# A change to a kernel

A Trainium2 kernel in raw Bass. Each change is traced through the code before it is run; then its result is given, and at the end why.

## The inputs

From the reference program:

~~~python
D_MODEL = 1024
BATCH = 1
SEQ = 256
DEPTH = 2
N_MIXERS = 2
N_MOBA = (DEPTH + 1) // 2
N_GDN = DEPTH // 2
MOBA_HEAD_DIM = 128
MOBA_HEADS = D_MODEL // MOBA_HEAD_DIM
MOBA_WIDTH = MOBA_HEADS * MOBA_HEAD_DIM
MOBA_BLOCK = 256
MOBA_TOP_K = 3
MOBA_Q_CHUNK = 64
MOBA_IN = 4 * MOBA_WIDTH
GDN_HEAD_DIM = 128
GDN_HEADS = D_MODEL // GDN_HEAD_DIM
GDN_WIDTH = GDN_HEADS * GDN_HEAD_DIM
GDN_CONV = 4
GDN_CHUNK = 64
GDN_IN = 4 * GDN_WIDTH + 2 * GDN_HEADS
DEEPNORM_ALPHA = (2.0 * DEPTH) ** 0.25
DEEPNORM_BETA = (8.0 * DEPTH) ** -0.25
LN_EPS = 1e-5
RMS_EPS = 1e-6
L2_EPS = 1e-6
ADA_INIT_SCALE = 0.1
NEG = -1e30
DEPTH_2 = 1
F32 = jnp.float32
EPS = 1e-6
MEM_LEN = 256
GRID_W = 64
CONV_W = 3
ML_HEADS = 4
ML_HEAD_DIM = 128
ML_WIDTH = ML_HEADS * ML_HEAD_DIM
ML_CHUNK = 64
NA_HEADS = 8
NA_HEAD_DIM = 64
NA_WIDTH = NA_HEADS * NA_HEAD_DIM
NA_WIN_ROWS_MAX = 8
NA_WIN_COLS = 16
XA_HEADS = 4
XA_HEAD_DIM = 128
XA_WIDTH = XA_HEADS * XA_HEAD_DIM
N_BRANCHES = 3
D_FF = 2816
def setup_inputs(seed=0):
    out = dict(first_inputs(seed))
    for name, value in second_inputs(seed + 1).items():
        if name != "x":
            out[name + "_2"] = value
    return out
def setup_inputs(seed=0):
    import zlib
    import numpy as np
    out = dict(_drawn_inputs(seed))
    spreads = {}
    factors = {'ln_g': 3.083,
     'gdn_norm_w': 25.836,
     'b_ml_igate_2': 64.0,
     'b_ml_conv_2': 21.582,
     'ml_norm_g_2': 19.131,
     'na_rpb_2': 28.637,
     'mem_norm_g_2': 8.0,
     'b_merge_gate_2': 8.0,
     'b_ffn_conv_2': 20.674,
     'ln_b': 4.091,
     'ffn_norm_g_2': 5.72}
    for name, (base, spread) in spreads.items():
        noise = np.random.default_rng([zlib.crc32(name.encode()), seed]).standard_normal(out[name].shape)
        drawn = base * np.exp(spread * noise) if base else spread * noise
        out[name] = __import__('jax').numpy.asarray(drawn.astype(out[name].dtype))
    for name, factor in factors.items():
        out[name] = (out[name] * factor).astype(out[name].dtype)
    return out
~~~

## The kernel

This version passes the check below. Parts that the changes do not touch are left out, as marked.

~~~python
from contextlib import ExitStack
import numpy as np
import concourse.bass as bass
from concourse import mybir
F32 = mybir.dt.float32
F32R = mybir.dt.float32r
ALU = mybir.AluOpType
ACT = mybir.ActivationFunctionType
X = mybir.AxisListType.X
P = 128
D = 1024
KT = D // P
S = 256
NEG = -1e30
DEPTH = 2
ALPHA = (2.0 * DEPTH) ** 0.25
LN_EPS = 1e-5
EPS = 1e-6
FF = 2816
FT = FF // P
UNIT = 8
GROUP = 4
PAIR = 2
RAW = 4
ADA = 48
LEVELS = 7
STAGES = [("moba_in", 32), ("moba_out", 8), ("gdn_in", 32), ("gdn_out", 8),
          ("mem_kv", 8), ("w_in", 32), ("merge", 24), ("branch", 12), ("w_out", 8), ("ffn_up", 44),
          ("ffn_down", 24)]
FIRST = {}
_n = 0
for _name, _count in STAGES:
    FIRST[_name] = _n
    _n += _count
UNITS = _n
LOADED = {n: 16 + f + (32 if f else 0) for n, f in FIRST.items()}
STRIDE = {n: 8 if n == "moba_in" else 4 for n in FIRST}
COUNT = dict(STAGES)
# ... lines 39 to 42 left out
PCOL = {}
# ... lines 44 to 49 left out
CCOL = {}
# ... lines 51 to 59 left out
        _program(nc, io, ctx)
def _program(nc, io, ctx):
# ... lines 62 to 71 stand in the diff
        ("_exp",): [("moba", 16), ("na", 16), ("xa", 8)],
        ("_high",): [("na", 8), ("xa", 4)],
        ("_turned", "_natural"): [("moba_v", 4), ("mem_v", 2), ("ml_v", 2), ("na_v", 2)],
        ("_hi", "_lo"): [(f"in{n}", KT) for n in range(6)] + [("in6m", 4), ("in7", KT), ("in8", KT), ("in9", FT)],
# ... lines 76 to 84 left out
    def sem(name):
        name = shared.get(name, name)
        if name not in sems:
            sems[name] = ctx.enter_context(nc.semaphore(name))
        return sems[name]
    def after(name, n):
        return sem(name), n + start.get(name, 0)
    raw = sb("raw", [P, RAW, PAIR * UNIT * P])
    w_hi = sb("w_hi", [P, GROUP, UNIT * P], F32R)
    w_lo = sb("w_lo", [P, GROUP, UNIT * P], F32R)
    in_hi = sb("in_hi", [P, FT, S], F32R)
    in_lo = sb("in_lo", [P, FT, S], F32R)
    x_t = sb("x_t", [P, KT, S])
    proj = sb("proj", [P, 32, S])
    params = sb("params", [P, NPARAM])
    consts = sb("consts", [P, NCONST])
    gdn_wg = sb("gdn_wg", [P, KT, 16])
    ml_wg = sb("ml_wg", [P, KT, 2 * ML_ROWS])
# ... lines 103 to 108 stand in the diff
    mcol = sb("mcol", [P, 2, 2, ML_ROWS])
    small = sb("small", [P, 2, 16])
    work = sb("work", [P, 5 * 1024])
    memkv = sb("memkv", [P, 8, S])
    mem_vnat = sb("mem_vnat", [P, 2, 4 * P])
    ps = ctx.enter_context(nc.psum_tensor("ps", [P, 8, 512], F32))
# ... lines 115 to 118 left out
    sq = area(0, KT, S)
    h_t = area(2048, KT, S)
# ... lines 121 to 124 left out
    bias = [area(4096, 2, S), area(4608, 2, S)]
# ... lines 126 to 140 left out
    ones = consts[:, CCOL["fw"]:CCOL["fw"] + P]
    def param(name, k=0, n=1, rows_=P):
        return params[0:rows_, PCOL[name] + k:PCOL[name] + k + n]
# ... lines 144 to 146 left out
    def half(bank, k):
        return ps[:, bank, k * S:(k + 1) * S]
    def flat(t):
        return t.rearrange("p a b -> p (a b)")
    loaded, hi_done, lo_done, unit_done, taken = (sem(n) for n in
        ("pair_loaded", "unit_hi", "unit_lo", "unit_multiplied", "bank_taken"))
    def all_taken(name, n=None):
        return GROUP + FIRST[name] + (COUNT[name] if n is None else n)
    block = ctx.enter_context(nc.Block())
    @block.sync
    def _(sp):
        sp.dma_start(params[:], io["params"]).then_inc(sem("params_in"), 16)
        sp.dma_start(consts[:], io["consts"]).then_inc(sem("consts_in"), 16)
        sp.dma_start(x_t[:], io["x_t"]).then_inc(sem("x_in"), 16)
        sp.dma_start(gdn_wg[:], io["gdn_wg"]).then_inc(sem("gate_w_in"), 16)
        sp.dma_start(ml_wg[:], io["ml_wg"]).then_inc(sem("gate_w_in"), 16)
        def load(g, src, i=None):
# ... lines 164 to 181 left out
        with sp.Fori(0, 8) as i:
            for c in range(RAW):
                src, first = (io["moba_in"], c) if c < 2 else (io["ada"], 6 + c)
                load(8 + c, src[bass.ds(i * 2 + first, 1)].rearrange("a p n -> (a p) n"), i)
        for name, units in STAGES[1:]:
# ... lines 187 to 190 left out
            done = head + (pairs - head) // RAW * RAW
# ... lines 192 to 195 left out
        sp.wait_ge(*after("final_done", KT))
        sp.dma_start(io["out"], proj[:, 0:KT, :]).then_inc(sem("out_stored"), 16)
# ... lines 198 to 215 stand in the diff
                for m, (b, k) in enumerate(blocks):
# ... lines 217 to 219 left out
        def sum_tiles(out, src, ready, name, tiles=KT):
            for k in range(tiles):
                pe.wait_ge(*after(ready, k + 1))
                mm = pe.matmul(out, ones, src[:, k, :], start=(k == 0), stop=(k == tiles - 1))
            mm.then_inc(sem(name), 1)
        def transposes(src, tiles, banks, name, per_bank=2):
            for t in range(tiles):
                bank = banks[(t // 2) % len(banks)]
# ... lines 228 to 263 left out
        def add_partitions(chunks, name):
            for c in range(chunks):
                for n in range(KT):
                    mm = pe.matmul(ps[:, 7, c * KT + n:c * KT + n + 1], acc[:, c, n * P:(n + 1) * P], ones[:, 0:1],
                                   start=True, stop=True)
            mm.then_inc(sem(name), 1)
# ... lines 270 to 277 stand in the diff
        transposes(proj[:, 16:24, :], 8, (4, 5, 6), "moba_v")
        pe.wait_ge(*after("moba_v_natural", 4))
# ... lines 280 to 299 stand in the diff
                mm = pe.transpose(ps[:, 6, (2 * n + c) * 8:(2 * n + c) * 8 + 8], rows[0:8, r, c * P:(c + 1) * P],
                                  ident[0:8, 0:8])
        mm.then_inc(sem("gdn_cols"), 1)
        for t in range(16):
# ... lines 304 to 306 left out
            pe.matmul(half(t % 4, 0), ones, gsq[:, t % 4, :], start=True, stop=True).then_inc(sem("gdn_sum"), 1)
# ... lines 308 to 346 left out
                        mm.then_inc(sem("gdn_p"), 1)
# ... lines 348 to 351 left out
                    mm.then_inc(sem("gdn_p"), 1)
# ... lines 353 to 398 left out
        for h in range(8):
            pe.wait_ge(*after("gdn_osq", h + 1))
# ... lines 401 to 414 stand in the diff
                               start=(k == 0), stop=(k == KT - 1))
# ... lines 416 to 422 stand in the diff
        for n in range(2):
# ... lines 424 to 457 left out
        for h in range(4):
            pe.wait_ge(*after("ml_hsq", h + 1))
            pe.matmul(half(h, 0), ones, gsq[:, h, :], start=True, stop=True).then_inc(sem("ml_hsum"), 1)
# ... lines 461 to 466 left out
        pe.wait_ge(*after("na_out", 8))
# ... lines 468 to 474 stand in the diff
        first = FIRST["branch"]
        for i in range(3):
            for u in range(GROUP):
                n = first + GROUP * i + u
                pe.wait_ge(lo_done, LOADED["branch"] + GROUP * i + u + 1)
                pe.wait_ge(taken, n + 1)
# ... lines 481 to 492 stand in the diff
                pe.wait_ge(lo_done, i * 12 + (LOADED["ffn_down"] + u + 1))
# ... lines 494 to 501 stand in the diff
        def link(ins):
            act_in[0] += 1
            ins.then_inc(sem("act_chain"), 1)
            act.wait_ge(*after("act_chain", act_in[0]))
        def high_part(r, u, i=None, stride=0):
            c = slice((r % PAIR) * UNIT * P, (r % PAIR + 1) * UNIT * P)
            if i is None:
                act.wait_ge(loaded, r // PAIR + 1)
                src = raw[:, (r // PAIR) % RAW, c]
            else:
                act.wait_ge(loaded, i * (stride // PAIR) + (r // PAIR + 1))
                slot = (i * (stride // PAIR) + r // PAIR) % RAW
                src = raw[:, bass.ds(slot, 1), c].rearrange("p a b -> p (a b)")
            act.copy(w_hi[:, u, :], src).then_inc(hi_done, 1)
        def high(name, n):
            if FIRST[name] + n >= GROUP:
                act.wait_ge(unit_done, FIRST[name] + n - GROUP + 1)
            high_part(LOADED[name] + n, n % GROUP)
        def project(name, evac, first_group=0, groups=None):
            first = FIRST[name]
            groups = COUNT[name] // GROUP if groups is None else groups
            with act.Fori(first_group, first_group + groups) as i:
                for u in range(GROUP):
                    act.wait_ge(unit_done, i * GROUP + (first + u + 1))
                    evac(i, u)
                    high_part(LOADED[name] + STRIDE[name] + u, u, i, STRIDE[name])
        def plain(dst):
            def evac(i, u):
                act.copy(dst[:, bass.ds(i * GROUP + u, 1), :], ps[:, u:u + 1, 0:S]).then_inc(taken, 1)
            return evac
        def split(tag, tiles, src, ready, ready_at, base=0):
# ... lines 533 to 543 stand in the diff
                           ).then_inc(sem(f"{tag}_root"), 1)
        def eps_col(eps):
            return small[:, 1, 15:16] if eps == LN_EPS else small[:, 1, 14:15]
        def gdn_root(act, t):
            act.wait_ge(*after("gdn_sum", t + 1))
# ... lines 549 to 558 stand in the diff
        act.wait_ge(*after("params_in", 16))
        act.activation(cs[:], param("c", 0, 8), ACT.Silu).then_inc(sem("cs_ready"), 1)
        act.wait_ge(*after("cs_ready", 1))
        for n in range(GROUP):
            high("moba_in", n)
# ... lines 564 to 571 left out
        def attention(name, heads, finish):
            for h in range(heads + 1):
                if h < heads:
                    act.wait_ge(*after(f"{name}_max", h + 1))
                    for qt in range(2):
                        act.activation(lg[h % 2][:, qt, :], lg[h % 2][:, qt, :], ACT.Exp,
                                       bias=small[:, 0, 4 * (h % 2) + qt:4 * (h % 2) + qt + 1],
# ... lines 579 to 582 left out
                if h < heads:
# ... lines 584 to 586 left out
                    act.copy(flat(pt), ps[:, 6, :]).then_inc(sem(f"{name}_pt"), 1)
        act.wait_ge(taken, all_taken("moba_in"))
        act.activation(proj[:, 24:32, :], proj[:, 24:32, :], ACT.Silu).then_inc(sem("moba_z"), 1)
        natural("moba_v", 8, (4, 5, 6), vnat)
        def moba_finish(h):
# ... lines 592 to 612 stand in the diff
        act.wait_ge(*after("gdn_z", 1))
        link(act.activation(rows[0:8, 1, :], rows[0:8, 0, :], ACT.Abs))
        link(act.activation(rows[0:8, 1, :], rows[0:8, 1, :], ACT.Exp, scale=-1.0))
        act.activation(rows[0:8, 1, :], rows[0:8, 1, :], ACT.Ln, bias=1.0).then_inc(sem("gdn_ln"), 1)
        def evac_conv(i, u):
            act.wait_ge(*after("conv_free", i * GROUP + (u + 1)))
# ... lines 619 to 624 stand in the diff
        act.wait_ge(*after("conv_free", GROUP + 24))
# ... lines 626 to 629 left out
        act.copy(gcol[:].rearrange("p a b c -> p (a b c)"), ps[:, 6, 0:32]).then_inc(sem("gdn_col_done"), 1)
        for t in range(16):
# ... lines 632 to 634 left out
            act.activation(gsq[:, t % 4, :], proj[:, t, :], ACT.Square).then_inc(sem("gdn_sq"), 1)
# ... lines 636 to 641 left out
        for sg in range(2):
# ... lines 643 to 666 left out
            act.copy(flat(u0), ps[:, 6, :]).then_inc(sem("gdn_u0s"), 1)
            act.wait_ge(*after("gdn_w", sg + 1))
            act.mul(flat(wn), ps[:, 7, :], -1.0).then_inc(sem("gdn_ws"), 1)
            for q in range(2):
                act.wait_ge(*after("gdn_ot", 2 * sg + q + 1))
                act.copy(flat(proj[:, 4 * sg + 2 * q:4 * sg + 2 * q + 2, :]), ps[:, 2 + q, :]).then_inc(sem("gdn_o"), 1)
        for h in range(8):
# ... lines 674 to 676 left out
            act.activation(gsq[:, h % 4, :], proj[:, h, :], ACT.Square).then_inc(sem("gdn_osq"), 1)
            if h >= 3:
# ... lines 679 to 697 stand in the diff
        link(act.activation(rows[:, 2, :], rows[:, 2, :], ACT.Exp, scale=-1.0))
        act.activation(rows[:, 2, :], rows[:, 2, :], ACT.Ln, bias=1.0).then_inc(sem("ml_ln"), 1)
        project("w_in", plain(proj))
        act.wait_ge(taken, all_taken("w_in"))
# ... lines 702 to 727 left out
        def high_of(name, base, h, rows_):
# ... lines 729 to 731 left out
            act.copy(in_hi[p0:p0 + rows_, base + t, :], ps[p0:p0 + rows_, 7, 0:S]).then_inc(sem(f"{name}_high"), 1)
# ... lines 733 to 735 left out
        def evac_gate(i, u):
            act.activation(proj[:, bass.ds(i * GROUP + u, 1), :], ps[:, u:u + 1, 0:S], ACT.Sigmoid,
                           bias=params[:, bass.ds(i * GROUP + (PCOL["merge_b"] + u), 1)]).then_inc(taken, 1)
        act.wait_ge(*after("in6m_lo", 4))
        project("merge", evac_gate)
        act.wait_ge(taken, all_taken("merge"))
# ... lines 742 to 749 stand in the diff
        with act.Fori(0, COUNT["ffn_up"] // GROUP) as i:
            for m in range(2):
                act.wait_ge(unit_done, i * GROUP + (first + 2 * m + 1))
                act.wait_ge(*after("ffn_pair_free", i * 2 + (m + 1)))
                act.copy(cin[m][:, 1:1 + S], ps[:, 2 * m, 0:S]).then_inc(taken, 1)
                act.wait_ge(unit_done, i * GROUP + (first + 2 * m + 2))
                act.copy(fbuf[m][:, 1, :], ps[:, 2 * m + 1, 0:S]).then_inc(taken, 1)
                for u in (2 * m, 2 * m + 1):
                    high_part(LOADED["ffn_up"] + GROUP + u, u, i, GROUP)
# ... lines 759 to 773 stand in the diff
        count = [0]
        def link(ins):
            count[0] += 1
            ins.then_inc(sem("dve_chain"), 1)
            dve.wait_ge(*after("dve_chain", count[0]))
# ... lines 779 to 786 left out
        def low(name, n):
            dve.wait_ge(hi_done, FIRST[name] + n + 1)
            low_part(unit_at(LOADED[name] + n), n % GROUP)
# ... lines 790 to 792 left out
        def project(name, before=None, first_group=0, groups=None):
            groups = COUNT[name] // GROUP if groups is None else groups
            with dve.Fori(first_group, first_group + groups) as i:
                for u in range(GROUP):
                    if before:
                        before(i, u)
                    low_in_loop(name, i, u)
        def split(tag, tiles, src, base=0):
            for k in range(tiles):
                dve.wait_ge(*after(f"{tag}_hi", k + 1))
                dve.tensor_tensor(in_lo[:, base + k, :], src(k), in_hi[:, base + k, :].bitcast(F32), ALU.subtract
                                  ).then_inc(sem(f"{tag}_lo"), 1)
        def h_tile(k):
            return h_t[:, k, :]
# ... lines 807 to 825 left out
        def modulation(at, chunks, name):
# ... lines 827 to 830 left out
            scale = flat_mod[:, one_plus:one_plus + KT]
            link(dve.tensor_scalar(scale, scale, 1.0, None, ALU.add))
        modulation(0, 2, "mod_first")
        dve.wait_ge(*after("x_in", 16))
        for k in range(KT):
# ... lines 836 to 842 stand in the diff
                r = LOADED["moba_in"] + GROUP + u
                dve.wait_ge(loaded, i * (8 // PAIR) + (r // PAIR + 1))
                dve.wait_ge(lo_done, i * 8 + r)
                a = acc[:, bass.ds(i // 2, 1), :].rearrange("p a b -> p (a b)")
                dve.scalar_tensor_tensor(a, unit_at(r, i, 8), cs[:, bass.ds((i % 2) * GROUP + u, 1)], a,
                                         ALU.mult, ALU.add).then_inc(lo_done, 1)
            for u in range(GROUP):
# ... lines 850 to 855 stand in the diff
                    dve.wait_ge(*after(f"{name}_scores", h + 1))
# ... lines 857 to 865 left out
                    for qt in range(2):
                        ins = dve.tensor_scalar(lg[h % 2][:, qt, :], lg[h % 2][:, qt, :], a[:, qt:qt + 1], None, ALU.mult)
# ... lines 868 to 876 left out
        def moba_logits(h):
            for qt in range(2):
                ins = dve.scalar_tensor_tensor(lg[h % 2][:, qt, :], half(4 + h % 2, qt), float(P) ** -0.5,
                                               strip("neg", qt), ALU.mult, ALU.add)
            ins.then_inc(sem("moba_logits"), 1)
        def moba_finish(h):
# ... lines 883 to 885 left out
            dve.tensor_tensor(gated[h % 2], half(7, 0), proj[:, 24 + h, :], ALU.mult).then_inc(sem("moba_out"), 1)
            dve.wait_ge(*after("in1_hi", h + 1))
            dve.tensor_tensor(in_lo[:, h, :], gated[h % 2], in_hi[:, h, :].bitcast(F32), ALU.subtract
# ... lines 889 to 920 stand in the diff
        dve.tensor_scalar(rows[0:8, 0, :], ps[0:8, 6, 0:S], param("dt_bias", 0, 1, 8), None, ALU.add
                          ).then_inc(sem("gdn_z"), 1)
        dve.wait_ge(*after("gdn_ln", 1))
        link(dve.scalar_tensor_tensor(rows[0:8, 0, :], rows[0:8, 0, :], 0.0, rows[0:8, 1, :], ALU.max, ALU.add))
        dve.wait_ge(*after("gdn_a", 1))
        link(dve.tensor_scalar(rows[0:8, 0, :], rows[0:8, 0, :], gexp[0:8, 2, 0:1], -1.0, ALU.mult, ALU.mult))
        for c in range(2):
            ins = dve.tensor_tensor_scan(rows[0:8, 2, c * P:(c + 1) * P], rows[0:8, 4, c * P:(c + 1) * P],
                                         rows[0:8, 0, c * P:(c + 1) * P], 0.0, ALU.add, ALU.add)
        ins.then_inc(sem("gdn_rows"), 1)
        def conv(i, u):
            first = FIRST["gdn_in"]
# ... lines 933 to 999 left out
        for h in range(8):
            dve.wait_ge(*after("gdn_rms", h + 1))
            link(dve.reciprocal(rb[:, h % 4, :], rb[:, h % 4, :]))
# ... lines 1003 to 1016 stand in the diff
        dve.tensor_scalar(rows[:, 1, :], ps[0:ML_ROWS, 7, 0:S], param("b_fg", 0, 1, ML_ROWS), None, ALU.add
                          ).then_inc(sem("ml_pre"), 1)
        dve.wait_ge(*after("ml_ln", 1))
        link(dve.scalar_tensor_tensor(rows[:, 1, :], rows[:, 1, :], 0.0, rows[:, 2, :], ALU.min, ALU.subtract))
# ... lines 1021 to 1090 left out
        first = FIRST["branch"]
        for n in range(COUNT["branch"]):
# ... lines 1093 to 1095 left out
            gate = proj[:, 8 * b + 2 * u:8 * b + 2 * u + 2, :]
            dst = h_t[:, 2 * u:2 * u + 2, :]
            if b == 0:
                ins = dve.tensor_tensor(dst, gate, out, ALU.mult)
            else:
                ins = dve.tensor_tensor(gate, gate, out, ALU.mult)
            ins.then_inc(taken, 1)
            if b:
                dve.wait_ge(taken, all_taken("branch", n + 1))
                ins = dve.tensor_tensor(dst, dst, gate, ALU.add).then_inc(sem("merged"), 1)
            else:
# ... lines 1107 to 1118 stand in the diff
            dve.memset(cin[m][:, 1 + S:2 + S], 0.0).then_inc(sem("edges"), 1)
        dve.wait_ge(*after("edges", GROUP + 4))
        dve.sem_inc(sem("ffn_pair_free"), 2)
        first = FIRST["ffn_up"]
        with dve.Fori(0, COUNT["ffn_up"] // GROUP) as i:
            for m in range(2):
                dve.wait_ge(taken, i * GROUP + (GROUP + first + 2 * m + 1))
# ... lines 1126 to 1133 left out
                for u in (2 * m, 2 * m + 1):
                    low_in_loop("ffn_up", i, u)
                dve.wait_ge(*after("ffn_gelu", i * 2 + (m + 1)))
                dve.wait_ge(taken, i * GROUP + (GROUP + first + 2 * m + 2))
                dve.tensor_tensor(proj[:, bass.ds(i * 2 + m, 1), :], fbuf[m][:, 0:1, :], fbuf[m][:, 1:2, :], ALU.mult
# ... lines 1139 to 1155 stand in the diff
                g = 2 * sg + p
                for m in range(2):
                    pool.wait_ge(*after("gdn_qe", 2 * g + m + 1))
                    ins = pool.tensor_tensor(qg[:, 2 * p + m, :], qg[:, 2 * p + m, :], proj[:, 2 * g + m, P:S], ALU.mult)
                ins.then_inc(sem("gdn_qg"), 1)
            for lv in range(LEVELS):
                for p in range(2):
# ... lines 1163 to 1169 left out
                    else:
                        pool.wait_ge(*after("gdn_p", n - 1))
# ... lines 1172 to 1174 left out
                    if lv == 0:
                        pool.wait_ge(*after("gdn_a0", g + 1))
# ... lines 1177 to 1184 stand in the diff
                for qt in range(2):
                    pool.tensor_tensor(eb[:, 2 * d + qt, :], eb[:, 2 * d + qt, :], strip(name, qt), ALU.mult
                                       ).then_inc(sem("ml_masked"), 1)
        pool.wait_ge(*after("ml_hsum", 4))
        for h in range(8):
            if h >= 2:
                pool.wait_ge(*after("na_logits", h - 1))
            pool.dma_start(bias[h % 2], io["na_bias"][h]).then_inc(sem("na_bias_in"), 16)
# ... lines 1193 to 1198 stand in the diff
    out = {
# ... lines 1200 to 1227 left out
def kernel(**inputs):
# ... lines 1229 to 1232 left out
    w_in = t["w_in_2"][0]
# ... lines 1234 to 1252 left out
    a["x_t"] = _tiles(t["x"][0])
# ... lines 1254 to 1278 left out
    io = {n: nc.dram_tensor(f"in_{n}", v.shape, F32, kind="ExternalInput").ap() for n, v in a.items()}
    io["out"] = nc.dram_tensor("out_t", (P, KT, S), F32, kind="ExternalOutput").ap()
# ... lines 1281 to 1284 left out
~~~

## The check

Each version is built for the chip and then run in the instruction-level simulator with its race detector on. The run must end, and the outputs must be finite and agree with the reference within bounds. A version can fail by a data race, a semaphore race, a deadlock, NaN or inf, wrong values, a read of memory that it has not written, or a refusal by the build. The simulator fills memory that was never written with NaN and refuses most reads of bytes that still belong to an earlier tile. The race detector takes semaphore waits and drains, with what follows from them, as order. Queue order serves between TensorE's matmuls and transposes, except in the row-tile case below; on another engine it does not order a compute instruction's write after an earlier compute instruction's read, whatever the distance. It also counts as data races, when nothing orders them, two engines on one PSUM bank and 32-partition quadrant, reads included; two matmuls from different row tiles of one tiling mode into one bank and quadrant; and two Pool instructions in which different Q7 cores both read or both write the same 16 partitions, the cores being counted from each operand's start partition. A wait on an engine's compute instruction covers its earlier compute instructions. Most reads of SBUF or PSUM bytes last written under another tensor's name are refused, padding included.

## Change 1, to the kernel above

~~~diff
--- before.py
+++ after.py
@@ -62,10 +62,10 @@
     def sb(name, shape, dt=F32):
         return ctx.enter_context(nc.sbuf_tensor(name, shape, dt))
     turns = {
-        ("_res",): [("ln0", KT), ("ln1", KT), ("ffn", KT), ("final", KT)],
+        ("_total",): [(n, KT - 1) for n in ("ln0", "ln1", "ffn", "final")],
         ("_sum",): [("ln0", 1), ("ln1", 1)],
-        ("_root", "_sumsq"): [("ln0", 1), ("ln1", 1), ("mem", 1), ("mix", 1), ("ffn", 1), ("final", 1)],
-        ("_sq",): [(n, KT) for n in ("ln0", "ln1", "mem", "mix", "ffn", "final")],
+        ("_root", "_sumsq"): [("ln0", 1), ("mem", 1), ("ln1", 1), ("mix", 1), ("ffn", 1), ("final", 1)],
+        ("_sq",): [(n, KT) for n in ("ln0", "mem", "ln1", "mix", "ffn", "final")],
         ("_centred", "_scaled", "_x"): [("ln0", KT), ("ln1", KT)],
         ("_scores", "_logits", "_max", "_probs", "_turned_p", "_pt", "_pv", "_out"):
             [("moba", 8), ("na", 8), ("xa", 4)],
@@ -103,6 +103,7 @@
     cs = sb("cs", [P, KT])
     mod = sb("mod", [P, 2, 24])
     stat = sb("stat", [P, 2, S])
+    ln_bias = sb("ln_bias", [P, 2, KT])
     rows = sb("rows", [ML_ROWS, 6, S])
     gcol = sb("gcol", [P, 2, 2, 8])
     gexp = sb("gexp", [P, 3, 8])
@@ -198,18 +199,29 @@
         sp.wait_ge(*after("out_stored", 16))
     @block.tensor
     def _(pe):
-        def project(name, a_hi, a_lo, first_in=0, width=S):
+        def unit(u, tag=None, base=0):
+            for n, (w, a) in enumerate(((w_hi, in_hi), (w_hi, in_lo), (w_lo, in_hi))):
+                for k in range(UNIT):
+                    if tag and n < 2:
+                        pe.wait_ge(*after(f"{tag}_{('hi', 'lo')[n]}", k + 1))
+                    mm = pe.matmul(half(u, 0), w[:, u, k * P:(k + 1) * P], a[:, base + k, :],
+                                   start=(n == 0 and k == 0), stop=(n == 2 and k == UNIT - 1))
+            mm.then_inc(unit_done, 1)
+        def project(name, tag, first_group=0, groups=None):
             first = FIRST[name]
-            with pe.Fori(0, COUNT[name] // GROUP) as i:
+            groups = COUNT[name] // GROUP if groups is None else groups
+            with pe.Fori(first_group, first_group + groups) as i:
                 for u in range(GROUP):
                     pe.wait_ge(lo_done, i * STRIDE[name] + (LOADED[name] + u + 1))
                     pe.wait_ge(taken, i * GROUP + (first + u + 1))
-                    out = ps[:, u, 0:width]
-                    for n, (w, a) in enumerate(((w_hi, a_hi), (w_hi, a_lo), (w_lo, a_hi))):
-                        for k in range(UNIT):
-                            mm = pe.matmul(out, w[:, u, k * P:(k + 1) * P], a[:, first_in + k, :],
-                                           start=(n == 0 and k == 0), stop=(n == 2 and k == UNIT - 1))
-                    mm.then_inc(unit_done, 1)
+                    unit(u, tag if u == 0 else None)
+        def project_short(name, tag, base=0, between={}):
+            for n in range(COUNT[name]):
+                pe.wait_ge(lo_done, LOADED[name] + n + 1)
+                pe.wait_ge(taken, FIRST[name] + n + 1)
+                unit(n % GROUP, tag if n == 0 else None, base)
+                if n in between:
+                    between[n]()
         def split_mm(out, u, blocks, start, stop):
             last = len(blocks) - 1
             for n, (w, a) in enumerate(((w_hi, in_hi), (w_hi, in_lo), (w_lo, in_hi))):
@@ -270,8 +282,7 @@
         pe.wait_ge(*after("consts_in", 16))
         pe.wait_ge(lo_done, 16)
         add_partitions(2, "mod_first")
-        pe.wait_ge(*after("in0_lo", KT))
-        project("moba_in", in_hi, in_lo)
+        project("moba_in", "in0")
         pe.wait_ge(lo_done, LOADED["moba_out"])
         add_partitions(4, "mod_rest")
         pe.wait_ge(taken, all_taken("moba_in"))
@@ -280,20 +291,22 @@
         pe.wait_ge(*after("mod_read", 1))
         attention("moba", 8, lambda h: proj[:, h, :], lambda h: proj[:, 8 + h, :],
                   lambda h, kt: vnat[:, kt, h * P:(h + 1) * P])
-        pe.wait_ge(*after("in1_lo", KT))
-        project("moba_out", in_hi, in_lo)
-        def norm_sums(tag, centred):
-            if centred:
-                sum_tiles(half(4, 0), x_t, f"{tag}_res", f"{tag}_sum")
+        project("moba_out", "in1")
+        def sum_total(bank, tag, name):
+            pe.wait_ge(*after(f"{tag}_total", KT - 1))
+            pe.matmul(half(bank, 0), ones, stat[:, 0, :], start=True, stop=True).then_inc(sem(name), 1)
+        def sum_squares(tag):
             sum_tiles(half(5, 0), sq, f"{tag}_sq", f"{tag}_sumsq")
-        norm_sums("ln0", True)
-        pe.wait_ge(*after("in2_lo", KT))
+        sum_total(4, "ln0", "ln0_sum")
+        sum_squares("ln0")
+        pe.wait_ge(*after("h1", KT))
+        pe.wait_ge(*after("gate_w_in", 32))
         for r in range(2):
             for k in range(KT):
                 mm = pe.matmul(ps[0:8, 6 + r, 0:S], gdn_wg[:, k, 8 * r:8 * r + 8], h_t[:, k, :],
                                start=(k == 0), stop=(k == KT - 1))
         mm.then_inc(sem("gdn_gates"), 1)
-        project("gdn_in", in_hi, in_lo)
+        project("gdn_in", "in2")
         pe.wait_ge(*after("gdn_rows", 2))
         for n, r in enumerate((2, 3)):
             for c in range(2):
@@ -401,14 +414,11 @@
             if h >= 4:
                 pe.wait_ge(*after("gdn_rms", h - 3))
             pe.matmul(half(h % 4, 0), ones, gsq[:, h % 4, :], start=True, stop=True).then_inc(sem("gdn_osum"), 1)
-        pe.wait_ge(*after("in3_lo", KT))
-        project("gdn_out", in_hi, in_lo)
-        norm_sums("ln1", True)
-        norm_sums("mem", False)
-        pe.wait_ge(*after("in4_lo", KT))
-        project("mem_kv", in_hi, in_lo)
-        norm_sums("mix", False)
-        pe.wait_ge(*after("in5_lo", KT))
+        pe.wait_ge(*after("gdn_rms", 8))
+        project_short("gdn_out", "in3", between={2: lambda: sum_squares("mem")})
+        sum_total(4, "ln1", "ln1_sum")
+        project_short("mem_kv", "in4", base=8, between={1: lambda: sum_squares("ln1"), 4: lambda: sum_squares("mix")})
+        pe.wait_ge(*after("mix_h", KT))
         for r in range(2):
             for k in range(KT):
                 mm = pe.matmul(ps[0:ML_ROWS, 6 + r, 0:S], ml_wg[:, k, ML_ROWS * r:ML_ROWS * (r + 1)], h_t[:, k, :],
@@ -416,7 +426,7 @@
         mm.then_inc(sem("ml_gates"), 1)
         pe.wait_ge(taken, all_taken("mem_kv"))
         transposes(memkv[:, 4:8, :], 4, (4, 5), "mem_v")
-        project("w_in", in_hi, in_lo)
+        project("w_in", "in5")
         pe.wait_ge(taken, all_taken("w_in"))
         pe.wait_ge(*after("mem_v_natural", 2))
         pe.wait_ge(*after("ml_gate_rows", 1))
@@ -468,7 +478,7 @@
         attention("xa", 4, lambda h: proj[:, 28 + h, :], lambda h: memkv[:, h, :],
                   lambda h, kt: mem_vnat[:, kt, h * P:(h + 1) * P])
         pe.wait_ge(*after("ml_rms", 4))
-        project("merge", in_hi, in_lo)
+        project("merge", None)
         pe.wait_ge(*after("in6m_lo", 4))
         pe.wait_ge(*after("na_out", 8))
         pe.wait_ge(*after("xa_out", 4))
@@ -481,12 +491,9 @@
                 for t in range(2):
                     mm = split_mm(half(u, t), u, [(4 * t + k, 8 + 4 * i + k) for k in range(4)], True, True)
                 mm.then_inc(unit_done, 1)
-        pe.wait_ge(*after("in7_lo", KT))
-        project("w_out", in_hi, in_lo)
-        norm_sums("ffn", False)
-        pe.wait_ge(*after("in8_lo", KT))
-        project("ffn_up", in_hi, in_lo)
-        pe.wait_ge(*after("in9_lo", FT))
+        project("w_out", "in7")
+        sum_total(5, "ffn", "ffn_sumsq")
+        project("ffn_up", "in8")
         first = FIRST["ffn_down"]
         with pe.Fori(0, 2) as i:
             for u in range(12):
@@ -494,8 +501,10 @@
                 if u % 3 == 0:
                     pe.wait_ge(taken, i * 4 + (first + u // 3 + 1))
                 blocks = [(b, 8 * (u % 3) + b) for b in range(UNIT if u % 3 < 2 else FT - 2 * UNIT)]
+                if u < 3:
+                    pe.wait_ge(*after("in9_lo", blocks[-1][1] + 1))
                 split_mm(ps[:, u // 3, 0:S], u % GROUP, blocks, u % 3 == 0, u % 3 == 2).then_inc(unit_done, 1)
-        norm_sums("final", False)
+        sum_total(5, "final", "final_sumsq")
     @block.scalar
     def _(act):
         act_in = [0]
@@ -533,11 +542,15 @@
             for k in range(tiles):
                 act.wait_ge(*after(ready, ready_at(k)))
                 act.copy(in_hi[:, base + k, :], src(k)).then_inc(sem(f"{tag}_hi"), 1)
+        def square(tag, src, k):
+            act.activation(sq[:, k, :], src[:, k, :], ACT.Square).then_inc(sem(f"{tag}_sq"), 1)
         def squares(tag, src, ready=None):
             for k in range(KT):
                 if ready:
                     act.wait_ge(*after(ready, k + 1))
-                act.activation(sq[:, k, :], src[:, k, :], ACT.Square).then_inc(sem(f"{tag}_sq"), 1)
+                square(tag, src, k)
+        def root_table():
+            link(act.activation(small[:, 1, 13:14], eps_col(EPS), ACT.Sqrt))
         def root(tag, eps):
             act.wait_ge(*after(f"{tag}_sumsq", 1))
             act.activation(stat[:, 1, :], half(5, 0), ACT.Sqrt, bias=eps_col(eps), scale=1.0 / D
@@ -549,10 +562,13 @@
             if t >= 4:
                 act.wait_ge(*after("gdn_unit", t - 3))
             act.activation(rb[:, t % 4, :], half(t % 4, 0), ACT.Sqrt, bias=eps_col(EPS)).then_inc(sem("gdn_len"), 1)
+        def gated_high(k):
+            act.wait_ge(*after("gdn_gated", k + 1))
+            act.copy(in_hi[:, k, :], proj[:, k, :]).then_inc(sem("in3_hi"), 1)
         def gdn_out_root(act, h):
             act.wait_ge(*after("gdn_osum", h + 1))
             if h >= 4:
-                act.wait_ge(*after("gdn_gated", h - 3))
+                gated_high(h - 4)
             act.activation(rb[:, h % 4, :], half(h % 4, 0), ACT.Sqrt, bias=eps_col(EPS), scale=1.0 / P
                            ).then_inc(sem("gdn_rms"), 1)
         act.sem_inc(taken, GROUP)
@@ -592,21 +608,19 @@
             act.wait_ge(*after("moba_out", h + 1))
             act.copy(in_hi[:, h, :], gated[h % 2]).then_inc(sem("in1_hi"), 1)
         attention("moba", 8, moba_finish)
-        project("moba_out", plain(proj))
-        def layer_norm(tag, layer, out_h):
-            squares(tag, x_t, f"{tag}_centred")
-            root(tag, LN_EPS)
-            for k in range(KT):
-                act.wait_ge(*after(f"{tag}_scaled", k + 1))
-                act.activation(x_t[:, k, :], sq[:, k, :], ACT.Identity, bias=param("ln_b", 8 * layer + k)
-                               ).then_inc(sem(f"{tag}_x"), 1)
-            if out_h:
-                for k in range(KT):
-                    act.wait_ge(*after(f"{tag}_x", k + 1))
-                    act.activation(h_t[:, k, :], x_t[:, k, :], ACT.Identity, bias=mod[:, 1, k:k + 1],
-                                   scale=mod[:, 1, 8 + k:9 + k]).then_inc(sem("h1"), 1)
-        layer_norm("ln0", 0, True)
-        split("in2", KT, lambda k: h_t[:, k, :], "h1", lambda k: k + 1)
+        root_table()
+        for n in range(KT):
+            high("moba_out", n + GROUP)
+        squares("ln0", x_t, "ln0_centred")
+        root("ln0", LN_EPS)
+        for k in range(KT + 1):
+            if k < KT:
+                act.wait_ge(*after("ln0_scaled", k + 1))
+                act.activation(h_t[:, k, :], sq[:, k, :], ACT.Identity, bias=ln_bias[:, 0, k:k + 1],
+                               scale=mod[:, 1, 8 + k:9 + k]).then_inc(sem("h1"), 1)
+            if k >= 1:
+                act.wait_ge(*after("h1", k))
+                act.copy(in_hi[:, k - 1, :], h_t[:, k - 1, :]).then_inc(sem("in2_hi"), 1)
         act.activation(gexp[0:8, 2, 0:1], param("a_log", 0, 1, 8), ACT.Exp).then_inc(sem("gdn_a"), 1)
         act.wait_ge(*after("gdn_gates", 1))
         act.activation(rows[0:8, 3, :], ps[0:8, 7, 0:S], ACT.Sigmoid).then_inc(sem("gdn_rows"), 1)
@@ -619,6 +633,7 @@
             act.copy(cin[u][:, 3:3 + S], ps[:, u, 0:S])
             act.activation(proj[:, bass.ds(i * GROUP + u, 1), :], ps[:, u:u + 1, 0:S], ACT.Copy,
                            scale=params[:, bass.ds(i * GROUP + (PCOL["gdn_conv"] + 72 + u), 1)]).then_inc(taken, 1)
+        act.wait_ge(*after("ln0_x", KT))
         project("gdn_in", evac_conv, groups=6)
         project("gdn_in", plain(proj), first_group=6, groups=2)
         act.wait_ge(taken, all_taken("gdn_in"))
@@ -679,19 +694,39 @@
                 gdn_out_root(act, h - 3)
         for h in range(5, 8):
             gdn_out_root(act, h)
-        split("in3", KT, lambda k: proj[:, k, :], "gdn_gated", lambda k: k + 1)
-        project("gdn_out", plain(proj))
-        layer_norm("ln1", 1, False)
+        for h in range(4, 8):
+            gated_high(h)
         act.wait_ge(*after("mem_in", 16))
-        act.wait_ge(*after("ln1_x", KT))
         squares("mem", proj[:, 8:16, :])
-        root("mem", EPS)
-        split("in4", KT, lambda k: h_t[:, k, :], "mem_h", lambda k: k + 1)
-        project("mem_kv", plain(memkv))
-        act.wait_ge(*after("ln1_x", KT))
-        squares("mix", x_t)
-        root("mix", EPS)
-        split("in5", KT, lambda k: h_t[:, k, :], "mix_h", lambda k: k + 1)
+        for n in range(KT):
+            high("gdn_out", n + GROUP)
+            if n == 3:
+                root("mem", EPS)
+            if n in (4, 5):
+                for k in range(4 * (n - 4), 4 * (n - 3)):
+                    act.wait_ge(*after("mem_h", k + 1))
+                    act.copy(in_hi[:, 8 + k, :], h_t[:, k, :]).then_inc(sem("in4_hi"), 1)
+        squares("ln1", x_t, "ln1_centred")
+        for n in range(KT):
+            act.wait_ge(unit_done, FIRST["mem_kv"] + n + 1)
+            act.copy(memkv[:, n, :], half(n % GROUP, 0)).then_inc(taken, 1)
+            high("mem_kv", n + GROUP)
+            if n == 1:
+                root("ln1", LN_EPS)
+                for k in range(KT + 1):
+                    if k < KT:
+                        act.wait_ge(*after("ln1_scaled", k + 1))
+                        act.activation(x_t[:, k, :], sq[:, k, :], ACT.Identity, bias=param("ln_b", 8 + k)
+                                       ).then_inc(sem("ln1_x"), 1)
+                    if k >= 1:
+                        act.wait_ge(*after("ln1_x", k))
+                        square("mix", x_t, k - 1)
+            if n == 4:
+                root("mix", EPS)
+            if n in (5, 6):
+                for k in range(4 * (n - 5), 4 * (n - 4)):
+                    act.wait_ge(*after("mix_h", k + 1))
+                    act.copy(in_hi[:, k, :], h_t[:, k, :]).then_inc(sem("in5_hi"), 1)
         natural("mem_v", 4, (4, 5), mem_vnat)
         act.wait_ge(*after("ml_pre", 2))
         link(act.activation(rows[:, 2, :], rows[:, 1, :], ACT.Abs))
@@ -742,8 +777,11 @@
         for n in range(COUNT["branch"]):
             high("branch", n + GROUP)
         split("in7", KT, lambda k: h_t[:, k, :], "merged", lambda k: 9 + k // 2)
-        project("w_out", plain(proj))
-        squares("ffn", x_t, "ffn_res")
+        root_table()
+        for n in range(KT):
+            high("w_out", n + GROUP)
+            act.wait_ge(taken, all_taken("w_out", n + 1))
+            square("ffn", x_t, n)
         root("ffn", EPS)
         split("in8", KT, lambda k: h_t[:, k, :], "ffn_h", lambda k: k + 1)
         first = FIRST["ffn_up"]
@@ -759,15 +797,17 @@
                 act.wait_ge(*after("ffn_conv", i * 6 + (3 * m + 3)))
                 act.activation(fbuf[m][:, 0, :], fbuf[m][:, 0, :], ACT.Gelu_apprx_tanh,
                                bias=params[:, bass.ds(i * 2 + (PCOL["ffn_conv_b"] + m), 1)]).then_inc(sem("ffn_gelu"), 1)
+        act.wait_ge(unit_done, first + COUNT["ffn_up"])
         split("in9", FT, lambda k: proj[:, k, :], "ffn_pair_free", lambda k: 2 + k + 1)
         first = FIRST["ffn_down"]
         for n in range(COUNT["ffn_down"]):
-            if n % 3 == 2:
-                act.wait_ge(unit_done, first + n + 1)
-                act.copy(proj[:, 22 + n // 3, :], ps[:, (n // 3) % 4, 0:S]).then_inc(taken, 1)
             if first + n + GROUP < UNITS:
                 high("ffn_down", n + GROUP)
-        squares("final", x_t, "final_res")
+            if n == 2:
+                root_table()
+            if n % 3 == 2:
+                act.wait_ge(taken, all_taken("ffn_down", n // 3 + 1))
+                square("final", x_t, n // 3)
         root("final", EPS)
     @block.vector
     def _(dve):
@@ -836,7 +876,6 @@
             dve.tensor_scalar(h_t[:, k, :], x_t[:, k, :], mod[:, 0, 8 + k:9 + k], mod[:, 0, k:k + 1], ALU.mult, ALU.add
                               ).then_inc(sem("h0"), 1)
         split("in0", KT, h_tile)
-        dve.tensor_scalar(x_t[:], x_t[:], ALPHA, None, ALU.mult).then_inc(sem("x_alpha"), 1)
         dve.wait_ge(*after("acc_zero", 1))
         with dve.Fori(0, 8) as i:
             for u in range(GROUP):
@@ -850,6 +889,9 @@
                 low_in_loop("moba_in", i, u)
         modulation(2, 4, "mod_rest")
         dve.sem_inc(sem("mod_read"), 1)
+        link(dve.tensor_tensor(ln_bias[:, 0, :], param("ln_b", 0, KT), mod[:, 1, 8:16], ALU.mult))
+        link(dve.tensor_tensor(ln_bias[:, 0, :], ln_bias[:, 0, :], mod[:, 1, 0:8], ALU.add))
+        link(dve.tensor_scalar(ln_bias[:, 1, :], param("ln_b", 0, KT), ALPHA, None, ALU.mult))
         def attention(name, heads, logits, finish):
             for h in range(heads + 1):
                 if h < heads:
@@ -889,32 +931,44 @@
                               ).then_inc(sem("in1_lo"), 1)
         dve.wait_ge(*after("moba_z", 1))
         attention("moba", 8, moba_logits, moba_finish)
-        project("moba_out")
-        def layer_norm(tag, layer, name):
-            dve.wait_ge(taken, all_taken(name))
+        def residual(name, n, gate=None, unit=None):
+            y = half(n % GROUP, 0)
+            dve.wait_ge(unit_done, FIRST[name] + (n if unit is None else unit) + 1)
+            if gate is None:
+                dve.tensor_tensor(x_t[:, n, :], x_t[:, n, :], y, ALU.add).then_inc(taken, 1)
+            else:
+                dve.scalar_tensor_tensor(x_t[:, n, :], y, gate, x_t[:, n, :], ALU.mult, ALU.add).then_inc(taken, 1)
+        def centre(tag):
+            dve.wait_ge(*after(f"{tag}_sum", 1))
             for k in range(KT):
-                dve.scalar_tensor_tensor(x_t[:, k, :], proj[:, k, :], mod[:, layer, 16 + k:17 + k], x_t[:, k, :],
-                                         ALU.mult, ALU.add).then_inc(sem(f"{tag}_res"), 1)
-            dve.wait_ge(*after(f"{tag}_sum", 1))
-            link(dve.tensor_scalar(stat[:, 0, :], half(4, 0), 1.0 / D, None, ALU.mult))
-            for k in range(KT):
-                dve.tensor_tensor(x_t[:, k, :], x_t[:, k, :], stat[:, 0, :], ALU.subtract
-                                  ).then_inc(sem(f"{tag}_centred"), 1)
+                dve.scalar_tensor_tensor(x_t[:, k, :], half(4, 0), -1.0 / D, x_t[:, k, :], ALU.mult, ALU.add
+                                         ).then_inc(sem(f"{tag}_centred"), 1)
+        def invert(tag):
             dve.wait_ge(*after(f"{tag}_root", 1))
             link(dve.reciprocal(stat[:, 1, :], stat[:, 1, :]))
-            for k in range(KT):
-                dve.scalar_tensor_tensor(sq[:, k, :], x_t[:, k, :], param("ln_g", 8 * layer + k), stat[:, 1, :],
-                                         ALU.mult, ALU.mult).then_inc(sem(f"{tag}_scaled"), 1)
-        def rms(tag, src, dst, gain, done):
-            dve.wait_ge(*after(f"{tag}_root", 1))
-            link(dve.reciprocal(stat[:, 1, :], stat[:, 1, :]))
-            for k in range(KT):
-                dve.scalar_tensor_tensor(dst[:, k, :], src[:, k, :], param(gain, k), stat[:, 1, :],
-                                         ALU.mult, ALU.mult).then_inc(sem(done), 1)
-        layer_norm("ln0", 0, "moba_out")
-        split("in2", KT, h_tile)
-        dve.wait_ge(*after("h1", KT))
-        dve.tensor_scalar(x_t[:], x_t[:], ALPHA, None, ALU.mult).then_inc(sem("x_alpha"), 1)
+        def scaled(src, dst, gain, k, done):
+            dve.scalar_tensor_tensor(dst[:, k, :], src[:, k, :], param(gain[0], gain[1] + k),
+                                     stat[:, 1, :], ALU.mult, ALU.mult).then_inc(sem(done), 1)
+        def low_input(tag, k, src, base=0):
+            dve.wait_ge(*after(f"{tag}_hi", k + 1))
+            dve.tensor_tensor(in_lo[:, base + k, :], src, in_hi[:, base + k, :].bitcast(F32), ALU.subtract
+                              ).then_inc(sem(f"{tag}_lo"), 1)
+        dve.wait_ge(*after("x_alpha", 1))
+        for n in range(KT):
+            residual("moba_out", n, mod[:, 0, 16 + n:17 + n])
+            low("moba_out", n + GROUP)
+        centre("ln0")
+        invert("ln0")
+        for k in range(KT + 2):
+            if k < KT:
+                scaled(x_t, sq, ("ln_g", 0), k, "ln0_scaled")
+            if k >= 2:
+                low_input("in2", k - 2, h_tile(k - 2))
+        dve.wait_ge(*after("ln0_scaled", KT))
+        for k in range(KT):
+            dve.tensor_scalar(x_t[:, k, :], sq[:, k, :], ALPHA, ln_bias[:, 1, k:k + 1], ALU.mult, ALU.add
+                              ).then_inc(sem("ln0_x"), 1)
+        dve.wait_ge(*after("ln0_x", KT))
         for m in range(GROUP):
             dve.memset(cin[m][:, 0:3], 0.0).then_inc(sem("edges"), 1)
         dve.wait_ge(*after("gdn_gates", 1))
@@ -1003,14 +1057,34 @@
             link(dve.scalar_tensor_tensor(proj[:, h, :], proj[:, h, :], param("gdn_norm"), rb[:, h % 4, :],
                                           ALU.mult, ALU.mult))
             dve.tensor_tensor(proj[:, h, :], proj[:, h, :], proj[:, 24 + h, :], ALU.mult).then_inc(sem("gdn_gated"), 1)
-        split("in3", KT, lambda k: proj[:, k, :])
-        project("gdn_out")
-        layer_norm("ln1", 1, "gdn_out")
-        rms("mem", proj[:, 8:16, :], h_t, "mem_norm", "mem_h")
-        split("in4", KT, h_tile)
-        project("mem_kv")
-        rms("mix", x_t, h_t, "mix_norm", "mix_h")
-        split("in5", KT, h_tile)
+            if h >= 1:
+                low_input("in3", h - 1, proj[:, h - 1, :])
+        low_input("in3", KT - 1, proj[:, KT - 1, :])
+        for n in range(KT):
+            residual("gdn_out", n, mod[:, 1, 16 + n:17 + n])
+            low("gdn_out", n + GROUP)
+            if n == 3:
+                invert("mem")
+            if n in (3, 4):
+                for k in range(4 * (n - 3), 4 * (n - 2)):
+                    scaled(proj[:, 8:16, :], h_t, ("mem_norm", 0), k, "mem_h")
+            if n in (5, 6):
+                for k in range(4 * (n - 5), 4 * (n - 4)):
+                    low_input("in4", k, h_tile(k), base=8)
+        centre("ln1")
+        for n in range(KT):
+            low("mem_kv", n + GROUP)
+            if n == 1:
+                invert("ln1")
+                for k in range(KT):
+                    scaled(x_t, sq, ("ln_g", 8), k, "ln1_scaled")
+            if n == 4:
+                invert("mix")
+                for k in range(KT):
+                    scaled(x_t, h_t, ("mix_norm", 0), k, "mix_h")
+            if n in (5, 6):
+                for k in range(4 * (n - 5), 4 * (n - 4)):
+                    low_input("in5", k, h_tile(k))
         dve.wait_ge(*after("ml_gates", 1))
         dve.tensor_scalar(rows[:, 0, :], ps[0:ML_ROWS, 6, 0:S], param("b_ig", 0, 1, ML_ROWS), None, ALU.add
                           ).then_inc(sem("ml_pre"), 1)
@@ -1107,12 +1181,15 @@
                 dve.sem_inc(sem("merged"), 1)
             low("branch", n + GROUP)
         split("in7", KT, h_tile)
-        project("w_out")
-        dve.wait_ge(taken, all_taken("w_out"))
-        for k in range(KT):
-            dve.tensor_tensor(x_t[:, k, :], x_t[:, k, :], proj[:, k, :], ALU.add).then_inc(sem("ffn_res"), 1)
-        rms("ffn", x_t, h_t, "ffn_norm", "ffn_h")
-        split("in8", KT, h_tile)
+        for n in range(KT):
+            residual("w_out", n)
+            low("w_out", n + GROUP)
+        invert("ffn")
+        for k in range(KT + 2):
+            if k < KT:
+                scaled(x_t, h_t, ("ffn_norm", 0), k, "ffn_h")
+            if k >= 2:
+                low_input("in8", k - 2, h_tile(k - 2))
         dve.wait_ge(*after("in8_lo", KT))
         for m in range(2):
             dve.memset(cin[m][:, 0:1], 0.0).then_inc(sem("edges"), 1)
@@ -1139,17 +1216,31 @@
                                   ).then_inc(sem("ffn_pair_free"), 1)
         split("in9", FT, lambda k: proj[:, k, :])
         first = FIRST["ffn_down"]
-        for n in range(COUNT["ffn_down"] - GROUP):
-            low("ffn_down", n + GROUP)
+        for n in range(COUNT["ffn_down"]):
+            if n % 3 == 2:
+                residual("ffn_down", n // 3, unit=n)
+            if first + n + GROUP < UNITS:
+                low("ffn_down", n + GROUP)
+        invert("final")
         for k in range(KT):
-            dve.wait_ge(taken, GROUP + first + k + 1)
-            dve.tensor_tensor(x_t[:, k, :], x_t[:, k, :], proj[:, 22 + k, :], ALU.add).then_inc(sem("final_res"), 1)
-        rms("final", x_t, proj, "final_norm", "final_done")
+            scaled(x_t, proj, ("final_norm", 0), k, "final_done")
     @block.gpsimd
     def _(pool):
         pool.wait_ge(*after("in0_lo", KT))
         pool.memset(acc[:], 0.0).then_inc(sem("acc_zero"), 1)
+        pool.wait_ge(*after("h0", KT))
+        pool.tensor_scalar(x_t[:], x_t[:], ALPHA, None, ALU.mult).then_inc(sem("x_alpha"), 1)
+        def total(tag, src, ready):
+            for k in range(1, KT):
+                pool.wait_ge(*ready(k))
+                if k == 1:
+                    ins = pool.tensor_tensor(stat[:, 0, :], src[:, 0, :], src[:, 1, :], ALU.add)
+                else:
+                    pool.wait_ge(*after(f"{tag}_total", k - 1))
+                    ins = pool.tensor_tensor(stat[:, 0, :], stat[:, 0, :], src[:, k, :], ALU.add)
+                ins.then_inc(sem(f"{tag}_total"), 1)
         pool.wait_ge(*after("consts_in", 16))
+        total("ln0", x_t, lambda k: (taken, all_taken("moba_out", k + 1)))
         pool.wait_ge(*after("gdn_unit", 16))
         for sg in range(2):
             for p in range(2):
@@ -1177,8 +1268,9 @@
                         incl = consts[:, CCOL["bw"] + P:CCOL["bw"] + 2 * P].rearrange(
                             "p (a b) -> p a b", a=1).to_broadcast([P, 4, P])
                         pool.tensor_tensor(aqk[p], aqk[p], incl, ALU.mult).then_inc(sem("gdn_aqk"), 1)
-        pool.wait_ge(*after("in3_lo", KT))
+        pool.wait_ge(*after("gdn_p", 4 * LEVELS))
         pool.dma_start(proj[:, 8:16, :], io["mem_t"]).then_inc(sem("mem_in"), 16)
+        total("ln1", x_t, lambda k: (taken, all_taken("gdn_out", k + 1)))
         for h in range(4):
             pool.wait_ge(*after("ml_exp", h + 1))
             for d, name in enumerate(("fw", "bw")):
@@ -1193,6 +1285,8 @@
             pool.wait_ge(*after("na_bias_in", 16 * (h + 1)))
             mask = consts[:, CCOL["colmask"]:CCOL["colmask"] + S].rearrange("p (a b) -> p a b", a=1).to_broadcast([P, 2, S])
             pool.tensor_tensor(bias[h % 2], bias[h % 2], mask, ALU.add).then_inc(sem("na_bias"), 1)
+        total("ffn", sq, lambda k: after("ffn_sq", k + 1))
+        total("final", sq, lambda k: after("final_sq", k + 1))
 def _constants():
     i, j = np.meshgrid(np.arange(P), np.arange(P), indexing="ij")
     one, zero = np.ones((P, P)), np.zeros((P, P))
~~~

### Trace

1. The hunks, in order.
- `turns`: `_res` becomes `_total` (7 per tag); `mem` moves before `ln1` in `_root`, `_sumsq` and `_sq`.
- New `ln_bias` [P,2,8], 64 bytes per partition.
- PE: `unit`, `project` with a tag, `project_short`, `sum_total` (banks 4 and 5), `sum_squares` (bank 5). Input waits become per tile; `gdn_rms` 8 and `gate_w_in` 32 are added.
- ACT: `root_table` writes `small[:,1,13]`; `high` loops replace `project` for moba_out, gdn_out, mem_kv and w_out; ln0 and ln1 are fused.
- DVE: `residual` reads PSUM and raises `taken`; `centre`, `invert`, `scaled`, `low_input` are new.
- Pool: the ALPHA scaling of `x_t`, `total` into `stat[:,0,:]`, and an earlier `mem_t` DMA into `proj[:,8:16]`.

2. Do the `turns` orders match execution? ACT runs squares ln0, root ln0, squares mem, root mem, squares ln1, root ln1, square mix, root mix, then ffn and final. PE sums in the same order, `mem` after gdn_out unit 2, `ln1` after mem_kv unit 1, `mix` after unit 4. `total` runs ln0, ln1, ffn, final with 7 increments each. The offsets agree.

3. Arithmetic. The old h was `(sq + b)*s + m`; `ln_bias[:,0]` is b·s + m, so `scale*sq + ln_bias` is equal. `x_t = ALPHA*sq + ALPHA*b` equals the old scaled result. Each step of `ln_bias` is linked, and ACT reads it only behind `ln0_scaled`. `centre` adds -1/D times the full sum, the same mean. Sums over tiles followed by one ones-matmul equal eight accumulated matmuls.

4. `x_t` scaling on Pool. DVE reads `x_t` for `h0`; Pool waits `h0` KT, multiplies in place, and DVE waits `x_alpha` 1 before the first `residual`. Closed.

5. Weight counts. `FIRST["moba_out"]` is 32 and LOADED is 80. The last moba_in group (i=7, stride 8) loads 16+56+8+u = 80+u, so units 0 to 3 are present. `high("moba_out", 4)` waits `unit_done` 33, the unit that last used slot 0; n=11 prefetches unit 3 of gdn_in. `low` waits `hi_done` FIRST+n+1, which carries that release to `w_lo`. For ffn_down both sides keep `first + n + GROUP < UNITS`.

6. `taken` has two writers. Could ACT's mem_kv increment overtake a DVE gdn_out increment? `sum_total(4, "ln1", ...)` stands before mem_kv on PE and needs seven Pool additions, the last behind `all_taken("gdn_out", 8)`. So no mem_kv unit exists before all eight DVE increments. For moba_out to gdn_in the bar is `h1`, behind the ln0 total; for w_out to ffn_up it is `ffn_sumsq`. For ffn_up to ffn_down, PE's wait on `in9_lo` 8 rests on ACT copies queued after every ffn_up evacuation. No ambiguous wait appears.

7. PSUM. Units use banks 0 to 3; each reuse waits `taken` from four units before, in ffn_down from four output tiles before. Before gdn_out, `gdn_rms` 8 frees the norm's banks 0 to 3. Bank 5: `ln1` squares come from ACT after root mem read the bank, and `mix` squares after root ln1. The mem_v transposes into 4 and 5 follow `mix_h` KT, hence after root mix. Does DVE still read bank 4 then? `centre` precedes `mix_h` in DVE's order and a wait covers earlier instructions. Operands of `residual` and `centre` have one PSUM tensor input, which VectorE may take.

8. `stat`. Slot 0 is rewritten by Pool for ln1 only after gdn_out `taken`, itself after PE units issued behind the ln0 matmul. Slot 1: root ln1 follows ACT's waits on `mem_h` 8; root mix follows `ln1_scaled` 8; root ffn follows `mix_h` 8; root final follows `ffn_h` 8. Each earlier reader has finished.

9. `sq` inside the fused ln1 loop. ACT reads `sq[k-1]` for `x_t`, then `square("mix", x_t, k-1)` overwrites it on the same engine, where queue order would not suffice. `act.wait_ge(*after("ln1_x", k))` stands between. The squares of ln1 overwrite what PE read for mem; root mem has already waited `mem_sumsq`. In w_out and ffn_down the squares feed Pool, and `cin` edges come after the root that needs the Pool total.

10. gdn_out deadlock run. DVE h=1 waits `in3_hi` 1, which ACT gives in root(4) after `gdn_gated` 1; root(4) needs `gdn_osum` 5, and PE needs `gdn_rms` 1. Present. DVE h=4 waits `in3_hi` 4, root(7), needing `gdn_gated` 4, given at h=3. In the matmul loop, ACT n=3 issues `high` of 7, then root mem; PE summed mem after unit 2. DVE n=3 lows 7, inverts, and gives `mem_h` 4. ACT n=4 issues `high` of 8 before waiting `mem_h`, so DVE's low of 8 is not blocked. DVE n=5 waits `in4_hi`, already issued at ACT n=4. In mem_kv, n=1 and n=4 run alike.

11. `in_hi` reuse. in4 goes to tiles 8 to 15 while gdn_out reads 0 to 7, and `project_short(..., base=8)` reads those. in5 writes 0 to 7 after mem_kv unit 5, when gdn_out is complete. in9 overwrites in8's tiles behind `act.wait_ge(unit_done, first + COUNT["ffn_up"])`; PE waits `in9_lo` 8, 16 and 22 for u = 0, 1, 2, the block ranges. The low copies wait on `_hi`.

12. The moved DMA. The old wait was `in3_lo` KT; the new one is `gdn_p` 4·7 = 28. Pool's own `gdn_p` wait of n - 1 for the previous level fits one increment per level and pair, 14 per `sg`, total 28: the last product of the last pair. Does anything still read keys in `proj[:,8:16]` afterwards? The printed later lines read `ps`, `proj` 0 to 8 and `proj` 24 to 32; `qg` uses 2g+m, at most 7. The remaining PE and DVE lines of that stage are left out, so this stays unproved but without a printed conflict.

13. Other places. `root_table` writes a column no printed line uses and is linked. `gate_w_in` is waited at 32, the sum of both DMAs. `cin` in gdn_in is written by ACT after `ln0_x` 8, so DVE's last reads of `sq` are over. 64 bytes of growth is small.

14. Weighing. No printed line shows a race, a cycle or a changed value. The riskiest new access is the early `mem_t` DMA, with `pool.wait_ge(*after("gdn_p", 4 * LEVELS))` as its guard; a hidden later key read would make a data race. The forecast is a pass.

Verdict before the run: it passes the check (chance of passing: 77 in 100).

### Result

The version passed the check.

## Why change 1 passed

A near version failed with a data race:

~~~text
PsumBankConflict: PSUM bank conflict (core 0): PE WRITE(ps) and the earlier Activation READ(ps) both use PSUM bank 0, partitions 0-31, and nothing orders them: the earlier instruction is Activation instruction #361 and engine PE is only synchronized with Activation instructions through #360.
Prior Instruction I-4532 : ACT Activation out=[dt.float32@work_set+1024:[[5120, 128], [1, 256]]] in=[dt.float32@ps_set:[[4096, 128], [1, 256]], dt.float32@small_set+30:[[32, 128], [1, 1]], 0.0078125, 0] func=ActivationFunctionType.Sqrt  update:S[gdn_rms]++1
[cut]
~~~

From that version to this one:

~~~diff
--- before.py
+++ after.py
@@ -415,4 +415,5 @@
                 pe.wait_ge(*after("gdn_rms", h - 3))
             pe.matmul(half(h % 4, 0), ones, gsq[:, h % 4, :], start=True, stop=True).then_inc(sem("gdn_osum"), 1)
+        pe.wait_ge(*after("gdn_rms", 8))
         project_short("gdn_out", "in3", between={2: lambda: sum_squares("mem")})
         sum_total(4, "ln1", "ln1_sum")
~~~

The place most easily broken is the start of gdn_out on PE. `project_short("gdn_out", "in3", ...)` writes PSUM banks 0 to 3, and without the added wait unit 0 would write bank 0 while ACT may still be taking a head norm out of it. Unit 0 waits per tile, and its first matmul into bank 0 needs only `in3_hi` 1 besides the weight and `taken` waits. `gdn_out_root(act, 4)` raises that in `gated_high(0)`, before its own Sqrt reads `half(0, 0)`. So `in3_hi` 1 does not cover that read. The line that does is `pe.wait_ge(*after("gdn_rms", 8))`: the eighth Sqrt and, by the check's rule, ACT's earlier instructions are then finished.

The near version differs only in lacking that line. Its message names a Sqrt with scale 0.0078125 = 1/128 that reads bank 0 and updates `gdn_rms`. PE is ordered only through #360, and the Sqrt is #361. That is likely h = 4 with the copy of `gated_high(0)` just ahead, since PE had already waited `gdn_rms` 1 for h = 0. The deciding rule, two engines on one PSUM bank and quadrant, reads included, is stated by the check and the Trainium skill's PSUM page. In the kernel before the change, PE's `in3_lo` KT wait protected this: ACT began the in3 copies only after every root.

On a chip. No chip run of this version is shown, and a pass in the simulator leaves that open.

The trace in hindsight. The forecast was right. Step 7 decided it: "Before gdn_out, `gdn_rms` 8 frees the norm's banks 0 to 3" names the line whose absence fails. It did not work out why the per-tile `in3_hi` wait would not have sufficed: `gated_high(0)` precedes the Sqrt of h = 4. Step 14 ranked the early `mem_t` DMA as riskiest; the near run points to bank 0 instead. Steps 12 and 14 rested on left-out lines: the count of 28 `gdn_p` increments and the later readers of `proj[:,8:16]` cannot be recounted from the print. The pass settles those doubts for the simulator only. The trace named no second fault.

To carry over. When one wait on a whole stage is split into per-tile waits, list the PSUM readers the old wait also covered. Check whether the first new signal is raised before or after the last of those reads on its engine.
